# A change to a kernel

A Trainium2 kernel in Tile for eight cores. Each change is traced through the code before it is run; then its result is given, and at the end why.

## The reference

~~~python
import jax, jax.numpy as jnp
from jax import lax
import numpy as np
D_MODEL = 1024
BATCH = 1
SEQ = 2048
DEPTH = 1
HEAD_DIM = 64
MIX_WIDTH = D_MODEL
FOURIER_WIDTH = MIX_WIDTH // 2
ATTN_WIDTH = MIX_WIDTH - FOURIER_WIDTH
N_FOURIER_GROUPS = FOURIER_WIDTH // HEAD_DIM
N_SLOTS = ATTN_WIDTH // HEAD_DIM
DILATED_CONFIGS = ((128, 1), (512, 4), (2048, 16))
N_CFG = len(DILATED_CONFIGS)
N_ATTN_HEADS = N_SLOTS * N_CFG
QKV_WIDTH = N_ATTN_HEADS * HEAD_DIM
IN_WIDTH = 2 * FOURIER_WIDTH + 3 * QKV_WIDTH + ATTN_WIDTH
SPLIT_POINTS = tuple(int(p) for p in np.cumsum([FOURIER_WIDTH, FOURIER_WIDTH, QKV_WIDTH, QKV_WIDTH, QKV_WIDTH]))
NORM_EPS = 1e-6
MASK_VALUE = -1e30
kernel_name = "hymba_fnet_longnet_encoder_block"
def alibi_slopes(n):
    return 2.0 ** (-8.0 * jnp.arange(1, n + 1, dtype=jnp.float32) / n)
def rms_norm(t, w):
    t32 = t.astype(jnp.float32)
    return t32 * lax.rsqrt(jnp.mean(t32 * t32, axis=-1, keepdims=True) + NORM_EPS) * w.astype(jnp.float32)
def dilated_window_attention(q, k, v, window, dilation, slopes):
    B, S, H, DH = q.shape
    radius = window // (2 * dilation)
    blk = radius
    L = S // dilation
    N = B * dilation
    nb = -(-L // blk)
    Lp = nb * blk
    def to_sub(t):
        return t.reshape(B, L, dilation, H, DH).transpose(0, 2, 1, 3, 4).reshape(N, L, H, DH)
    qs, ks, vs = to_sub(q), to_sub(k), to_sub(v)
    qb = jnp.pad(qs, ((0, 0), (0, Lp - L), (0, 0), (0, 0))).reshape(N, nb, blk, H, DH)
    pad_kv = ((0, 0), (blk, Lp - L + blk), (0, 0), (0, 0))
    kp = jnp.pad(ks, pad_kv).reshape(N, nb + 2, blk, H, DH)
    vp = jnp.pad(vs, pad_kv).reshape(N, nb + 2, blk, H, DH)
    kb = jnp.concatenate([kp[:, :-2], kp[:, 1:-1], kp[:, 2:]], axis=2)
    vb = jnp.concatenate([vp[:, :-2], vp[:, 1:-1], vp[:, 2:]], axis=2)
    scores = jnp.einsum('nbqhd,nbkhd->nbhqk', qb, kb)
    a = jnp.arange(blk)[:, None]
    c = jnp.arange(3 * blk)[None, :]
    rel = c - blk - a
    key_pos = jnp.arange(nb)[:, None, None] * blk - blk + c[None]
    valid = (jnp.abs(rel)[None] <= radius) & (key_pos >= 0) & (key_pos < L)
    dist = (jnp.abs(rel) * dilation).astype(jnp.float32)
    bias = -slopes[:, None, None] * dist[None]
    scores = jnp.where(valid[None, :, None], scores + bias[None, None], MASK_VALUE)
    m = jnp.max(scores, axis=-1, keepdims=True)
    p = jnp.exp(scores - m)
    s = jnp.sum(p, axis=-1, keepdims=True)
    o = jnp.einsum('nbhqk,nbkhd->nbqhd', p / s, vb)
    lse = (m + jnp.log(s))[..., 0].transpose(0, 1, 3, 2)
    o = o.reshape(N, Lp, H, DH)[:, :L].reshape(B, dilation, L, H, DH).transpose(0, 2, 1, 3, 4).reshape(B, S, H, DH)
    lse = lse.reshape(N, Lp, H)[:, :L].reshape(B, dilation, L, H).transpose(0, 2, 1, 3).reshape(B, S, H)
    return o, lse
def setup_float32(seed: int = 0) -> dict:
    key = jax.random.key(0)
    ks = jax.random.split(key, 7)
    x = jax.random.normal(ks[0], (BATCH, SEQ, D_MODEL), jnp.float32)
    norm_w = 1.0 + 0.02 * jax.random.normal(ks[1], (D_MODEL,), jnp.float32)
    w_in = jax.random.normal(ks[2], (D_MODEL, IN_WIDTH), jnp.float32) * D_MODEL ** -0.5
    q_norm_w = 1.0 + 0.02 * jax.random.normal(ks[3], (N_ATTN_HEADS, HEAD_DIM), jnp.float32)
    k_norm_w = 1.0 + 0.02 * jax.random.normal(ks[4], (N_ATTN_HEADS, HEAD_DIM), jnp.float32)
    w_fourier = jax.random.normal(ks[5], (N_FOURIER_GROUPS, HEAD_DIM, HEAD_DIM), jnp.float32) * HEAD_DIM ** -0.5
    w_out = jax.random.normal(ks[6], (MIX_WIDTH, D_MODEL), jnp.float32) * MIX_WIDTH ** -0.5
    return {"x": x, "norm_w": norm_w, "w_in": w_in, "q_norm_w": q_norm_w,
            "k_norm_w": k_norm_w, "w_fourier": w_fourier, "w_out": w_out}
def reference_float32(x, norm_w, w_in, q_norm_w, k_norm_w, w_fourier, w_out):
    B, S, _ = x.shape
    slopes = alibi_slopes(N_SLOTS)
    h = x.astype(jnp.float32)
    for _layer in range(DEPTH):
        hn = rms_norm(h, norm_w)
        proj = hn @ w_in.astype(jnp.float32)
        u_f, g_f, q, k, v, g_a = jnp.split(proj, SPLIT_POINTS, axis=-1)
        u_f = u_f.reshape(B, S, N_FOURIER_GROUPS, HEAD_DIM)
        f = jnp.fft.fft2(u_f, axes=(1, 3), norm="ortho").real.astype(jnp.float32)
        f = jnp.einsum('bsgc,gcd->bsgd', f, w_fourier.astype(jnp.float32)).reshape(B, S, FOURIER_WIDTH)
        y_f = f * jax.nn.silu(g_f)
        q = rms_norm(q.reshape(B, S, N_ATTN_HEADS, HEAD_DIM), q_norm_w) * HEAD_DIM ** -0.5
        k = rms_norm(k.reshape(B, S, N_ATTN_HEADS, HEAD_DIM), k_norm_w)
        v = v.reshape(B, S, N_ATTN_HEADS, HEAD_DIM)
        outs, lses = [], []
        for c, (window, dilation) in enumerate(DILATED_CONFIGS):
            sl = slice(c * N_SLOTS, (c + 1) * N_SLOTS)
            o_c, lse_c = dilated_window_attention(q[:, :, sl], k[:, :, sl], v[:, :, sl], window, dilation, slopes)
            outs.append(o_c)
            lses.append(lse_c)
        alpha = jax.nn.softmax(jnp.stack(lses, axis=0), axis=0)
        o = jnp.sum(alpha[..., None] * jnp.stack(outs, axis=0), axis=0).reshape(B, S, ATTN_WIDTH)
        y_a = o * jax.nn.silu(g_a)
        mixed = jnp.concatenate([y_f, y_a], axis=-1) @ w_out.astype(jnp.float32)
        h = h + mixed
    return h.astype(x.dtype)
_drawn_inputs = setup_float32
def setup_float32(seed=0):
    import zlib
    import numpy as np
    out = dict(_drawn_inputs(seed))
    spreads = {}
    factors = {'norm_w': 5.991, 'q_norm_w': 8.0, 'k_norm_w': 8.0}
    for name, (base, spread) in spreads.items():
        noise = np.random.default_rng([zlib.crc32(name.encode()), seed]).standard_normal(out[name].shape)
        drawn = base * np.exp(spread * noise) if base else spread * noise
        out[name] = __import__('jax').numpy.asarray(drawn.astype(out[name].dtype))
    for name, factor in factors.items():
        out[name] = (out[name] * factor).astype(out[name].dtype)
    return out
def setup_inputs():
    return {k: jnp.asarray(v).astype(jnp.bfloat16) for k, v in setup_float32(0).items()}
def reference(**inputs):
    out = reference_float32(**{k: v.astype(jnp.float32) for k, v in inputs.items()})
    return jax.tree.map(lambda v: v.astype(jnp.bfloat16), out)
~~~

## The kernel

This version passes the check below.

~~~python
import math
import ml_dtypes
import numpy as np
import concourse.bass as bass
from concourse import mybir
from concourse.libnrt import PhysicalAddress
from concourse.replica_groups import get_dma_mask_from_physical, logical_to_physical_core_id
BF = mybir.dt.bfloat16
FH = mybir.dt.float16
F32 = mybir.dt.float32
ACT = mybir.ActivationFunctionType
OP = mybir.AluOpType
GROUPS = [list(range(8))]
NEG = -1e30
def input_shard_spec():
    return {}
def _tables():
    p = np.arange(128)
    t = {}
    q = np.arange(128)[:, None]
    k = np.arange(256)[None, :] - 64
    rel = np.abs(k - q)
    bias = np.zeros((8, 128, 1664), np.float32)
    for s in range(8):
        for c, dil in enumerate((1, 4)):
            for v in range(3):
                b = np.where(rel <= 64, -(2.0 ** -(s + 1)) * dil * rel, NEG)
                if v == 1:
                    b[:, :64] = NEG
                if v == 2:
                    b[:, 192:] = NEG
                bias[s, :, c * 768 + v * 256:c * 768 + (v + 1) * 256] = b
        r3 = np.abs(q - np.arange(128)[None])
        bias[s, :, 1536:1664] = np.where(r3 <= 64, -(2.0 ** -(s + 1)) * 16 * r3, NEG)
    t["bias"] = bias
    cols = []
    at = {}
    def add(name, a):
        at[name] = (sum(c.shape[1] for c in cols), a.shape[1])
        cols.append(a.astype(np.float32))
    eye = np.eye(128)
    add("eye", eye)
    add("pair", ((p % 64)[:, None] == (p % 64)[None]) / 1024.0)
    add("ones", np.kron(np.eye(2), np.ones((64, 64))) / 64.0)
    add("f1m", (p // 16)[:, None] == np.arange(8)[None])
    add("f1r", (p % 16)[:, None] == np.arange(16)[None])
    add("f2m", (p // 4)[:, None] == np.arange(32)[None])
    add("f2r", (p % 4)[:, None] == np.arange(4)[None])
    add("b1m", (p % 8)[:, None] == np.arange(8)[None])
    add("b1r", (p // 8)[:, None] == np.arange(16)[None])
    add("b2m", (p % 32)[:, None] == np.arange(32)[None])
    add("b2r", (p // 32)[:, None] == np.arange(4)[None])
    kl, r = p // 16, p % 16
    k2, klc = p // 8, p % 8
    same = kl[:, None] == klc[None]
    ang = 2 * np.pi * r[:, None] * k2[None] / 16
    add("bc", np.cos(ang) * same)
    add("bs", np.sin(ang) * same)
    c64 = np.arange(64)
    a64 = 2 * np.pi * np.outer(c64, c64) / 64
    dd = np.zeros((128, 128))
    dd[:64, :64] = np.cos(a64)
    dd[:64, 64:] = -np.sin(a64)
    add("dd", dd)
    t["const"] = np.concatenate(cols, 1)
    t["at"] = at
    i = np.arange(128)
    ft = np.zeros((128, 16, 2, 128))
    for r_ in range(16):
        a = 2 * np.pi * ((16 * i + r_)[:, None] * i[None]) / 2048
        ft[:, r_, 0] = np.cos(a)
        ft[:, r_, 1] = np.sin(a)
    t["ft"] = ft
    return t
def kernel(tc, ins, outs):
    nc = tc.nc
    x = ins["x"][0]
    out = outs[0][0]
    w_in, w_out = ins["w_in"], ins["w_out"]
    T = _tables()
    bf = ml_dtypes.bfloat16
    d_bias = nc.inline_tensor(T["bias"].astype(bf), name="c_bias")
    d_const = nc.inline_tensor(T["const"].astype(bf), name="c_const")
    d_ft = nc.inline_tensor(T["ft"].astype(bf), name="c_ft")
    at = T["at"]
    ncst = T["const"].shape[1]
    d_turn = nc.dram_tensor("d_turn", [128, 16, 128], BF)
    d_v = nc.dram_tensor("d_v", [2560, 256], BF)
    with tc.sbuf_pool(name="sb", bufs=1) as sb, tc.sbuf_pool(name="wk", bufs=2) as wk, \
            tc.psum_pool(name="ps", bufs=3) as ps, tc.psum_pool(name="ps1", bufs=1) as ps1, \
            tc.psum_pool(name="ps2", bufs=2) as ps2:
        nc.scalar.add_instruction(mybir.InstLoadActFuncSet(
            name=nc.get_next_instruction_name(), engine=mybir.EngineType.Activation, act_func_set_id=6))
        pid = nc.sync.partition_id()
        def mm(*a, **k):
            tc.keep_in_program_order(nc.tensor.matmul(*a, **k))
        def tp(*a):
            tc.keep_in_program_order(nc.tensor.transpose(*a))
        xo = sb.tile([128, 4, 512], BF, name="xo")
        xv = x.rearrange("(j c i) (h f) -> c j h i f", j=4, c=8, h=2)
        def load_x(j):
            nc.sync.dma_start(out=xo[:, j, :], in_=xv[bass.ds(pid, 1), j].rearrange("a h i f -> (a h) i f"))
        cst = sb.tile([128, ncst], BF, name="cst")
        nc.scalar.dma_start(out=cst[:], in_=d_const[:, :])
        nwr = sb.tile([8, 128], BF, name="nwr")
        nc.scalar.dma_start(out=nwr[:], in_=ins["norm_w"].rearrange("(k p) -> k p", p=128))
        def C(name):
            a, n = at[name]
            return cst[:, a:a + n]
        eye = C("eye")
        def load_w(tile, slot, g):
            nc.sync.dma_start(
                out=tile[:, :, slot * 64:(slot + 1) * 64],
                in_=w_in.rearrange("(k p) f -> p k f", p=128)[:, :, bass.ds(pid * 64 + g * 512, 64)],
            )
        wt = {n: sb.tile([128, 8, 128], BF, name="w" + n) for n in "ABCG"}
        wv = sb.tile([128, 8, 256], BF, name="wv")
        bias = sb.tile([128, 1664], BF, name="bias")
        load_x(0)
        for i, g in enumerate((2, 3, 5, 6, 4, 7)):
            load_w(wt["ABC"[i // 2]], i % 2, g)
            if i in (1, 2, 3):
                load_x(i)
        hwr = sb.tile([1, 6, 64], BF, name="hwr")
        for i, n in enumerate(("q_norm_w", "k_norm_w")):
            nc.sync.dma_start(out=hwr[0:1, 3 * i:3 * i + 3, :], in_=ins[n].rearrange("(c s) d -> s c d", c=3)[bass.ds(pid, 1)])
        def load_rest(after):
            for t in (wv[0:1, 0, 0:256:64], bias[0:1, 0:1], wt["G"][0:1, 0, 0:128:64], ft[0:1, 0, 0, 0:1], wfg[0:1, 0:1], zero[0:1, 0, 0:1]):
                nc.vector.tensor_copy(out=t, in_=after.to_broadcast([1, t.shape[1]]))
            for a in (0, 2304):
                nc.sync.dma_start(out=d_v[a:a + 256, :].rearrange("(a p) c -> p a c", p=128), in_=zero[:])
            nc.sync.dma_start(out=bias[:], in_=d_bias[bass.ds(pid, 1), :, :].rearrange("a p f -> (a p) f"))
            for i, g in enumerate((8, 9, 10, 0)):
                load_w(wv, i, g)
            load_w(wt["G"], 0, 1)
            load_w(wt["G"], 1, 11)
            nc.sync.dma_start(out=ft[:], in_=d_ft[:, :, :, :])
            nc.sync.dma_start(out=wfg[:], in_=ins["w_fourier"][bass.ds(pid, 1), :, :].rearrange("a p f -> (a p) f"))
        wfg = sb.tile([64, 64], BF, name="wfg")
        zero = sb.tile([128, 2, 256], BF, name="zero")
        nc.gpsimd.memset(zero[:], 0.0)
        ft = sb.tile([128, 16, 2, 128], BF, name="ft", tag="t8")
        eps = sb.tile([128, 1], F32, name="eps")
        nc.vector.memset(eps[:], 1e-6)
        one = sb.tile([1, 1], BF, name="one")
        nc.vector.memset(one[:], 1.0)
        pw = ps1.tile([128, 8], F32, name="pw", tag="misc")
        mm(pw[:], lhsT=nwr[:], rhs=eye[0:8, 0:8], start=True, stop=True)
        nw = sb.tile([128, 8], F32, name="nw")
        nc.vector.tensor_copy(out=nw[:], in_=pw[:])
        hn = sb.tile([128, 4, 8, 512], FH, name="hn", tag="t32")
        pair = sb.tile([128, 128], F32, name="pair")
        nc.vector.tensor_copy(out=pair[:], in_=C("pair"))
        eyeh = sb.tile([128, 128], FH, name="eyeh")
        nc.vector.tensor_copy(out=eyeh[:], in_=eye)
        ss = sb.tile([128, 4], F32, name="ss")
        rs = sb.tile([128, 4], F32, name="rs")
        lnx = sb.tile([128, 4], F32, name="lnx")
        mine = sb.tile([128, 4, 8, 64], FH, name="mine", tag="t4a")
        with tc.collective(replica_groups=GROUPS, shared_outs=[hn[:]], sems=4) as cc:
            def pin(ins):
                tc.keep_in_program_order(ins)
            def square(j):
                sq = wk.tile([128, 512], F32, name="xsq", tag="wa")
                pin(nc.vector.tensor_tensor_reduce(
                    out=sq[:], in0=xo[:, j, :], in1=xo[:, j, :], scale=1.0, scalar=0.0, op0=OP.mult, op1=OP.add,
                    accum_out=ss[:, j:j + 1]))
            def normalise(j):
                pm = ps1.tile([128, 1], F32, name="pm", tag="misc")
                mm(pm[:], lhsT=pair[:], rhs=ss[:, j:j + 1], start=True, stop=True)
                nc.scalar.activation(out=lnx[:, j:j + 1], in_=pm[:], func=ACT.Ln, bias=eps[:, 0:1])
                nc.scalar.activation(out=rs[:, j:j + 1], in_=lnx[:, j:j + 1], func=ACT.Exp, scale=-0.5)
                xs = wk.tile([128, 512], FH, name="xs")
                pin(nc.vector.tensor_scalar(out=xs[:], in0=xo[:, j, :], scalar1=rs[:, j:j + 1], scalar2=None, op0=OP.mult))
                pt = ps.tile([128, 4, 128], FH, name="pt", tag="mm")
                for k in range(4):
                    tp(pt[:, k, :], xs[:, k * 128:(k + 1) * 128], eyeh[:])
                return pt
            def send(j, pt):
                pin(nc.vector.tensor_tensor(
                    out=mine[:, j].rearrange("p (h k) t -> p k h t", h=2), in0=pt[:].rearrange("p k (h t) -> p k h t", h=2),
                    in1=nw[:].rearrange("p (h k) -> p k h", h=2).unsqueeze(3).to_broadcast([128, 4, 2, 64]), op=OP.mult))
                inc = cc.remote_dma_broadcast_einops(
                    hn[:, j], mine[:, j].rearrange("p k t -> p (k t)"), remote_sem=cc.sems[j], repeat="R p f -> S p R f")
                cc.wait_inc(cc.sems[j], inc, acquire=[hn[:, j]])
            square(0)
            for j in range(4):
                pt = normalise(j)
                if j < 3:
                    square(j + 1)
                send(j, pt)
        load_rest(mine[0:1, 3, 0, 0:1])
        hw = sb.tile([128, 3], F32, name="hw")
        def head_weights():
            ph = ps1.tile([128, 3], F32, name="ph", tag="misc")
            for a in range(3):
                for h in range(2):
                    i = (0, 1, 3, 4, 2, 5)[2 * a + h]
                    mm(ph[h * 64:(h + 1) * 64, a:a + 1], lhsT=hwr[0:1, i, :], rhs=one[:], start=True, stop=True)
            nc.vector.tensor_copy(out=hw[:], in_=ph[:])
            nc.vector.tensor_scalar(out=hw[:, 0:1], in0=ph[:, 0:1], scalar1=0.125, scalar2=None, op0=OP.mult)
            nc.vector.tensor_scalar(out=hw[0:64, 2:3], in0=ph[0:64, 2:3], scalar1=0.125, scalar2=None, op0=OP.mult)
        def hview(j):
            return hn[:, j].rearrange("p c (k t) -> p c k t", k=8)
        nat = sb.tile([128, 8, 2048], FH, name="nat", tag="big")
        natv = nat[:].rearrange("p k (j c t) -> p j k c t", j=4, c=8)
        for j in range(4):
            nc.vector.tensor_copy(out=natv[:, j], in_=hview(j).rearrange("p c k t -> p k c t"))
        qk = sb.tile([128, 2048 + 2 * 2560 + 4096], FH, name="qk", tag="qk")
        q12 = qk[:, 0:2048]
        k1 = qk[:, 2048:4608]
        k2 = qk[:, 4608:7168]
        q3 = qk[:, 7168:9216]
        k3 = qk[:, 9216:11264]
        tc.keep_in_program_order(nc.gpsimd.memset(k1[64:128, :], 0.0))
        tc.keep_in_program_order(nc.gpsimd.memset(k2[0:64, :], 0.0))
        tc.keep_in_program_order(nc.gpsimd.memset(k3[64:128, :], 0.0))
        for k, lo in ((k1, 0), (k2, 64)):
            tc.keep_in_program_order(nc.gpsimd.memset(k[lo:lo + 64, 0:256], 0.0))
            tc.keep_in_program_order(nc.gpsimd.memset(k[lo:lo + 64, 2304:2560], 0.0))
        P1 = sb.tile([128, 16, 256], BF, name="P1")
        P2 = sb.tile([128, 16, 256], BF, name="P2")
        P3 = sb.tile([128, 16, 128], BF, name="P3")
        nm = sb.tile([128, 48], F32, name="nm")
        mb = sb.tile([128, 48], BF, name="mb")
        def soft(P, col, nk, bias_at, pS, idx):
            S = wk.tile([128, 256], F32, name="S", tag="S", bufs=4)
            nc.vector.tensor_tensor_reduce(
                out=S[:, 0:nk], in0=pS[:, 0:nk], in1=bias[:, bias_at:bias_at + nk], scale=-1.0, scalar=3e38,
                op0=OP.add, op1=OP.min, accum_out=nm[:, col:col + 1])
            nc.scalar.activation(out=P[:, idx, :], in_=S[:, 0:nk], func=ACT.Exp, scale=-1.0, bias=nm[:, col:col + 1])
        def att1(b):
            pS = ps2.tile([128, 256], F32, name="pS", tag="S")
            mm(pS[:], lhsT=q12[:, b * 128:(b + 1) * 128], rhs=k1[:, 192 + b * 128:448 + b * 128], start=True, stop=True)
            soft(P1, b, 256, {0: 256, 15: 512}.get(b, 0), pS, b)
        def att2(j, r4):
            pS = ps2.tile([128, 256], F32, name="pS", tag="S")
            q0 = j * 512 + r4
            mm(pS[:], lhsT=q12[:, q0:q0 + 509:4], rhs=k2[:, q0:q0 + 1021:4], start=True, stop=True)
            soft(P2, 16 + j * 4 + r4, 256, 768 + {0: 256, 3: 512}.get(j, 0), pS, j * 4 + r4)
        def att3(r):
            pS = ps2.tile([128, 256], F32, name="pS", tag="S")
            mm(pS[:, 0:128], lhsT=q3[:, r::16], rhs=k3[:, r::16], start=True, stop=True)
            soft(P3, 32 + r, 128, 1536, pS, r)
        def proj(wn, j, mid=None):
            pp = ps.tile([128, 512], F32, name="pp", tag="mm")
            for k in range(8):
                if k == 6 and mid:
                    mid()
                mm(pp[:], lhsT=wt[wn][:, k, :], rhs=hview(j)[:, :, k, :], start=(k == 0), stop=(k == 7))
            return pp
        ones_b = C("ones")
        def finish(j, a, pp, sq):
            pn = ps1.tile([128, 512], F32, name="pn", tag="misc")
            mm(pn[:], lhsT=ones_b, rhs=sq[:], start=True, stop=True)
            ln = wk.tile([128, 512], F32, name="ln", tag="wb")
            nc.scalar.activation(out=ln[:], in_=pn[:], func=ACT.Ln, bias=eps[:, 0:1])
            rr = wk.tile([128, 512], F32, name="rr", tag="wc")
            nc.scalar.activation(out=rr[:], in_=ln[:], func=ACT.Exp, scale=-0.5)
            t0 = j * 512
            parts = [
                [(q12[:, t0:t0 + 512], 0, 128)],
                [(k1[0:64, 256 + t0:768 + t0], 0, 64), (k2[64:128, 256 + t0:768 + t0], 64, 128)],
                [(q3[:, t0:t0 + 512], 0, 128), (k3[0:64, t0:t0 + 512], 64, 128)],
            ][a]
            for dst, lo, hi in parts:
                nc.vector.scalar_tensor_tensor(
                    out=dst, in0=pp[lo:hi, :], scalar=hw[lo:hi, a:a + 1], in1=rr[lo:hi, :], op0=OP.mult, op1=OP.mult)
        todo = []
        def score():
            if todo:
                f, *args = todo.pop(0)
                f(*args)
        prev = []
        def last():
            while prev:
                finish(*prev.pop(0))
        V1 = sb.tile([128, 17, 128], BF, name="V1")
        V2 = sb.tile([128, 20, 128], BF, name="V2")
        V3 = sb.tile([128, 16, 128], BF, name="V3")
        U = sb.tile([128, 16, 64], BF, name="U")
        for v in (V1, V2, V3):
            tc.keep_in_program_order(nc.gpsimd.memset(v[:, :, 0:64], 1.0))
        VS = sb.tile([128, 16, 256], BF, name="VS", tag="vs")
        pv = None
        def value(i, slots):
            nonlocal pv
            if i % 2 == 0:
                pv = ps2.tile([128, 2, 256], F32, name="pv", tag="O")
            for k in range(8):
                if k == 3:
                    last()
                if k in slots:
                    score()
                mm(pv[:, i % 2, :], lhsT=nat[:, k, i * 128:i * 128 + 128], rhs=wv[:, k, :], start=(k == 0), stop=(k == 7))
            if i % 2:
                nc.vector.tensor_copy(out=VS[:, i - 1:i + 1, :], in_=pv[:])
            if i % 4 == 3:
                t0 = 256 + (i // 4) * 512
                nc.sync.dma_start(out=d_v[t0:t0 + 512, :].rearrange("(b p) c -> p b c", p=128), in_=VS[:, i - 3:i + 1, :])
        for j in range(4):
            for a, wn in enumerate("ABC"):
                pp = proj(wn, j, last if j == 0 else score)
                sq = wk.tile([128, 512], BF, name="sq")
                nc.scalar.activation(out=sq[:], in_=pp[:], func=ACT.Square)
                prev.append((j, a, pp, sq))
                if j == 0 and a == 0:
                    head_weights()
                if j:
                    value(4 * (j - 1) + a, (6,))
            if j:
                value(4 * j - 1, (3, 6))
            todo += [(att1, b) for b in range(4 * j - 1, 4 * j + 3) if b >= 0]
            if j:
                todo += [(att2, j - 1, r4) for r4 in range(4)]
        todo += [(att1, 15)] + [(att2, 3, r4) for r4 in range(4)] + [(att3, r) for r in range(16)]
        for i in range(12, 16):
            value(i, (2, 4, 6))
        d_mid = d_v[256:2304, :].rearrange("(p r) c -> p r c", r=16)
        nc.sync.dma_start(out=U[:], in_=d_mid[:, :, 192:256])
        nc.sync.dma_start(out=V1[:, :, 64:128], in_=d_v[192:2368, 0:64].rearrange("(b p) c -> p b c", p=128))
        for j in range(5):
            nc.sync.dma_start(out=V2[:, j * 4:j * 4 + 4, 64:128], in_=d_v[j * 512:j * 512 + 512, 64:128].rearrange("(p r) c -> p r c", r=4))
        nc.sync.dma_start(out=V3[:, :, 64:128], in_=d_mid[:, :, 128:192])
        wo = sb.tile([128, 8, 1024], BF, name="wo", tag="qk")
        wov = w_out.rearrange("(s g d) f -> s d g f", s=2, d=64)
        for s in range(2):
            tc.keep_in_program_order(nc.sync.dma_start(out=wo[s * 64:(s + 1) * 64, :, :], in_=wov[s]))
        sg = sb.tile([128, 4, 512], BF, name="sg")
        gh = sb.tile([128, 4, 512], BF, name="gh")
        def gate(j, slots=()):
            pp = ps.tile([128, 512], F32, name="pp", tag="mm")
            for k in range(8):
                if k in slots:
                    score()
                mm(pp[:], lhsT=wt["G"][:, k, :], rhs=hview(j)[:, :, k, :], start=(k == 0), stop=(k == 7))
            nc.vector.tensor_copy(out=gh[:, j, :], in_=pp[:])
        def silu(j):
            e1 = wk.tile([128, 512], F32, name="e1", tag="wa")
            nc.scalar.activation(out=e1[:], in_=gh[:, j, :], func=ACT.Exp, scale=-1.0)
            e2 = wk.tile([128, 512], F32, name="e2", tag="wb")
            nc.scalar.activation(out=e2[:], in_=e1[:], func=ACT.Ln, bias=1.0)
            e3 = wk.tile([128, 512], F32, name="e3", tag="wc")
            nc.scalar.activation(out=e3[:], in_=e2[:], func=ACT.Exp, scale=-1.0)
            nc.gpsimd.tensor_tensor(out=sg[:, j, :], in0=gh[:, j, :], in1=e3[:], op=OP.mult)
        gate(0, (0, 1, 3, 4, 6, 7))
        gate(1, (0, 1, 3, 4, 6, 7))
        nc.vector.tensor_scalar(out=mb[:, 0:32], in0=nm[:, 0:32], scalar1=-1.0, scalar2=None, op0=OP.mult)
        l1 = sb.tile([128, 16, 8], BF, name="l1")
        nc.vector.tensor_tensor(
            out=l1[:], in0=mb[:, 0:16].unsqueeze(2).to_broadcast([128, 16, 8]),
            in1=C("f1m").unsqueeze(1).to_broadcast([128, 16, 8]), op=OP.mult)
        l2 = sb.tile([128, 4, 4, 32], BF, name="l2")
        for r4 in range(4):
            nc.vector.tensor_tensor(
                out=l2[:, r4], in0=mb[:, 16 + r4:32:4].unsqueeze(2).to_broadcast([128, 4, 32]),
                in1=C("f2m").unsqueeze(1).to_broadcast([128, 4, 32]), op=OP.mult)
        pl = ps1.tile([128, 2, 16], F32, name="pl", tag="misc")
        mm(pl[:, 0, :], lhsT=l1[:].rearrange("p b i -> p (b i)"), rhs=C("f1r"), start=True, stop=False, skip_group_check=True)
        for r4 in range(4):
            mm(pl[:, 1, r4::4], lhsT=l2[:, r4].rearrange("p j i -> p (j i)"), rhs=C("f2r"), start=False, stop=(r4 == 3), skip_group_check=True)
        while todo:
            score()
        nc.vector.tensor_scalar(out=mb[:, 32:48], in0=nm[:, 32:48], scalar1=-1.0, scalar2=None, op0=OP.mult)
        mt = sb.tile([128, 16], F32, name="mt")
        nc.vector.tensor_tensor(out=mt[:], in0=pl[:, 0, :], in1=mb[:, 32:48], op=OP.max)
        M = sb.tile([128, 16], BF, name="M")
        nc.vector.tensor_tensor(out=M[:], in0=pl[:, 1, :], in1=mt[:], op=OP.max)
        b1 = sb.tile([128, 8, 16], BF, name="b1")
        nc.vector.tensor_tensor(
            out=b1[:], in0=M[:].unsqueeze(1).to_broadcast([128, 8, 16]),
            in1=C("b1m").unsqueeze(2).to_broadcast([128, 8, 16]), op=OP.mult)
        b2 = sb.tile([128, 4, 32, 4], BF, name="b2")
        for r4 in range(4):
            nc.vector.tensor_tensor(
                out=b2[:, r4], in0=M[:, r4::4].unsqueeze(1).to_broadcast([128, 32, 4]),
                in1=C("b2m").unsqueeze(2).to_broadcast([128, 32, 4]), op=OP.mult)
        G = sb.tile([128, 16, 128], BF, name="G", tag="t4b")
        def fourier1(g):
            pg = ps.tile([128, 4, 2, 64], F32, name="pg", tag="mm")
            for b in range(4):
                r = g * 4 + b
                for z in range(2):
                    mm(pg[:, b, z, :], lhsT=ft[:, r, z, :], rhs=U[:, r, :], start=True, stop=True)
            e = nc.scalar.copy if g % 2 else nc.vector.tensor_copy
            e(out=G[:, g * 4:(g + 1) * 4, :], in_=pg[:].rearrange("p b z c -> p b (z c)"))
            if g % 2:
                nc.sync.dma_start(out=d_turn[:, g * 4 - 4:g * 4 + 4, :], in_=G[:, g * 4 - 4:g * 4 + 4, :])
        pwm = ps1.tile([128, 64], F32, name="pwm", tag="misc")
        mm(pwm[:], lhsT=C("dd")[0:64, :], rhs=wfg[:], start=True, stop=True)
        wm = sb.tile([128, 64], BF, name="wm")
        nc.vector.tensor_scalar(out=wm[:], in0=pwm[:], scalar1=1.0 / math.sqrt(2048 * 64), scalar2=None, op0=OP.mult)
        for g in range(4):
            fourier1(g)
        GT = sb.tile([128, 16, 192], BF, name="GT", tag="t6")
        d_kl = d_turn.rearrange("(kh kl) r c -> (kl r) kh c", kl=8)
        for h in range(2):
            nc.sync.dma_start(out=GT[:, h * 8:h * 8 + 8, 64:192], in_=d_kl[:, h * 8:h * 8 + 8, :])
        gate(2)
        pb = ps1.tile([128, 2, 16], F32, name="pb", tag="misc")
        mm(pb[:, 0, :], lhsT=b1[:].rearrange("p i r -> p (i r)"), rhs=C("b1r"), start=True, stop=False, skip_group_check=True)
        for r4 in range(4):
            mm(pb[:, 1, r4::4], lhsT=b2[:, r4].rearrange("p i q -> p (i q)"), rhs=C("b2r"), start=False, stop=(r4 == 3), skip_group_check=True)
        dm = sb.tile([128, 48], F32, name="dm")
        nc.vector.scalar_tensor_tensor(
            out=dm[:, 0:32], in0=nm[:, 0:32], scalar=-1.0, in1=pb[:].rearrange("p a b -> p (a b)"), op0=OP.mult, op1=OP.subtract)
        nc.vector.scalar_tensor_tensor(
            out=dm[:, 32:48], in0=nm[:, 32:48], scalar=-1.0, in1=M[:], op0=OP.mult, op1=OP.subtract)
        wc = sb.tile([128, 48], F32, name="wc")
        nc.scalar.activation(out=wc[:], in_=dm[:], func=ACT.Exp)
        gate(3)
        def scale(P, i, col, eng):
            w = wc[:, col:col + 1]
            if eng == "A":
                nc.scalar.activation(out=P[:, i, :], in_=P[:, i, :], func=ACT.Copy, scale=w)
            else:
                e = nc.vector if eng == "D" else nc.gpsimd
                e.tensor_scalar(out=P[:, i, :], in0=P[:, i, :], scalar1=w, scalar2=None, op0=OP.mult)
        for i in range(16):
            scale(P3, i, 32 + i, "D")
        for i in range(16):
            scale(P1, i, i, "D")
            scale(P2, i, 16 + i, "AAGAGAAG"[i % 8])
        PT = sb.tile([128, 80, 128], BF, name="PT", tag="big")
        P1T = PT[:, 0:32].rearrange("p (b h) q -> p b h q", h=2)
        P2T = PT[:, 32:64].rearrange("p (b h) q -> p b h q", h=2)
        P3T = PT[:, 64:80]
        n = nb = 0
        def evac(dst, src):
            nonlocal n
            n += 1
            if n % 2:
                nc.vector.tensor_copy(out=dst, in_=src)
            else:
                nc.scalar.copy(out=dst, in_=src)
        def bank(shape):
            nonlocal nb
            nb += 1
            return ps2.tile(shape, BF, name="pT", tag="SO"[nb % 2])
        def trans3(g):
            pt = bank([128, 8, 128])
            for b in range(8):
                tp(pt[:, b, :], P3[:, g * 8 + b, :], eye)
            evac(P3T[:, g * 8:(g + 1) * 8, :], pt[:])
        def trans(g):
            for P, PTx in ((P1, P1T), (P2, P2T)):
                pt = bank([128, 4, 2, 128])
                for b in range(4):
                    for h in range(2):
                        tp(pt[:, b, h, :], P[:, g * 4 + b, h * 128:(h + 1) * 128], eye)
                evac(PTx[:, g * 4:(g + 1) * 4], pt[:])
        for j in range(4):
            silu(j)
        trans3(0)
        trans3(1)
        nc.vector.tensor_scalar(out=GT[:, :, 0:64], in0=GT[:, :, 128:192], scalar1=-1.0, scalar2=None, op0=OP.mult)
        for g in range(4):
            trans(g)
        PQ = sb.tile([128, 2048], BF, name="PQ", tag="t4b")
        for be in range(4):
            pq = ps.tile([128, 512], F32, name="pq", tag="mm")
            pqv = pq[:].rearrange("p (k2 h kl) -> p k2 h kl", k2=16, h=4)
            for h in range(4):
                kh = 4 * be + h
                for z, (lo, tab) in enumerate(((64, "bc"), (0, "bs"))):
                    mm(pqv[:, :, h, :], lhsT=GT[:, kh, lo:lo + 128], rhs=C(tab).rearrange("p (k2 kl) -> p k2 kl", k2=16),
                                     start=(h == 0 and z == 0), stop=(h == 3 and z == 1), skip_group_check=True)
            nc.vector.tensor_copy(out=PQ[:].rearrange("p (k2 g f) -> p g k2 f", k2=16, g=4)[:, be], in_=pq[:].rearrange("p (k2 f) -> p k2 f", k2=16))
        y = sb.tile([128, 4, 512], BF, name="y", tag="vs")
        for j in range(4):
            pf = ps.tile([64, 512], F32, name="pf", tag="mm")
            mm(pf[:], lhsT=wm[:], rhs=PQ[:, j * 512:(j + 1) * 512], start=True, stop=True)
            nc.vector.tensor_tensor(out=y[0:64, j, :], in0=pf[:], in1=sg[0:64, j, :], op=OP.mult)
        yg = sb.tile([128, 4, 8, 64], BF, name="yg", tag="t8")
        fin = sb.tile([128, 4, 512], BF, name="fin", tag="t4a")
        allo = sb.tile([128, 4, 8, 512], BF, name="allo", tag="t32")
        outv = out.rearrange("(j c i) f -> j i c f", j=4, c=8)
        with tc.collective(replica_groups=GROUPS, shared_outs=[yg[:], allo[:]], sems=8) as cc:
            def pv(j):
                po = ps2.tile([128, 512], F32, name="po", tag="O")
                ops = []
                for r in range(16):
                    ops.append((po[:, r::16], V3[:, r, :], P3T[:, r, j * 32:(j + 1) * 32]))
                for b in range(4):
                    for h in range(2):
                        ops.append((po[:, b * 128:(b + 1) * 128], V1[:, 4 * j + b + h, :], P1T[:, 4 * j + b, h, :]))
                for r4 in range(4):
                    for h in range(2):
                        ops.append((po[:, r4::4], V2[:, (j + h) * 4 + r4, :], P2T[:, 4 * j + r4, h, :]))
                for i, (o_, l_, r_) in enumerate(ops):
                    mm(o_, lhsT=l_, rhs=r_, start=(i == 0), stop=(i == len(ops) - 1), skip_group_check=True)
                ld = wk.tile([64, 512], F32, name="ld", tag="wb")
                nc.scalar.activation(out=ld[:], in_=po[0:64, :], func=ACT.Ln)
                rd = wk.tile([128, 512], F32, name="rd", tag="wc")
                nc.scalar.activation(out=rd[64:128, :], in_=ld[:], func=ACT.Exp, scale=-1.0)
                ya = wk.tile([128, 512], F32, name="ya", tag="wa")
                nc.vector.tensor_tensor(out=ya[64:128, :], in0=po[64:128, :], in1=rd[64:128, :], op=OP.mult)
                nc.vector.tensor_tensor(out=y[64:128, j, :], in0=ya[64:128, :], in1=sg[64:128, j, :], op=OP.mult)
                inc = cc.remote_dma_broadcast_einops(
                    yg[:, j], y[:, j, :].rearrange("p (c t) -> p c t", c=8), remote_sem=cc.sems[j], rearrange="R p S f -> S p R f")
                cc.wait_inc(cc.sems[j], inc, acquire=[yg[:, j]])
            def project(j):
                pr = ps.tile([128, 512], F32, name="pr", tag="mm")
                for R in range(8):
                    for h in range(2):
                        mm(pr[h * 64:(h + 1) * 64, :], lhsT=yg[:, j, R, :], rhs=wo[:, R, h * 512:(h + 1) * 512],
                                         start=(R == 0), stop=(R == 7), skip_group_check=True)
                nc.vector.tensor_tensor(out=fin[:, j, :], in0=pr[:], in1=xo[:, j, :], op=OP.add)
                for arm in tc.SwitchCoreId([mybir.EngineType.Pool]):
                    base = arm.logical - arm.logical % 8
                    rank = arm.logical % 8
                    phys = [logical_to_physical_core_id(base + r, arm.node_id_4) for r in range(8)]
                    root = PhysicalAddress.from_phys(phys[0], node_id=arm.node_id_4)
                    if rank:
                        cc.remote_dma(
                            allo[:, j, rank, :], fin[:, j, :], remote_sem=cc.sems[4 + j], pid=root.pnc, routing_id=root.rid,
                            dma_engine_mask=get_dma_mask_from_physical(phys[rank], phys[0]))
                    else:
                        n = sum(get_dma_mask_from_physical(p_, phys[0]).bit_count() for p_ in phys[1:])
                        cc.wait_inc(cc.sems[4 + j], n, acquire=[allo[:, j]])
            for step in (pv, 0), (pv, 1), (pv, 2), (project, 0), (pv, 3), (project, 1), (project, 2), (project, 3):
                step[0](step[1])
        with tc.If(pid == 0):
            for j in range(4):
                for h in range(2):
                    nc.sync.dma_start(out=outv[j, :, 0, h * 512:(h + 1) * 512], in_=fin[h * 64:(h + 1) * 64, j, :])
                    nc.sync.dma_start(out=outv[j, :, 1:8, h * 512:(h + 1) * 512], in_=allo[h * 64:(h + 1) * 64, j, 1:8])
~~~

## The check

Each version is built for the chip and then run in the instruction-level simulator with its race detector on. The run must end, and the outputs must be finite and agree with the reference within bounds. A version can fail by a data race, a semaphore race, a deadlock, NaN or inf, wrong values, a read of memory that it has not written, or a refusal by the build. The simulator fills memory that was never written with NaN and refuses most reads of bytes that still belong to an earlier tile. Tile gives a tile its slot at its first write; tiles of one tag take their slots in the order in which the code first writes them, while other ready work may be reordered; a deadlock over slots is found when the kernel is built.

## Change 1, to the kernel above

~~~diff
--- before.py
+++ after.py
@@ -298,34 +298,29 @@
             if i % 4 == 3:
                 t0 = 256 + (i // 4) * 512
                 nc.sync.dma_start(out=d_v[t0:t0 + 512, :].rearrange("(b p) c -> p b c", p=128), in_=VS[:, i - 3:i + 1, :])
+        def mid():
+            last()
+            score()
         for j in range(4):
             for a, wn in enumerate("ABC"):
-                pp = proj(wn, j, last if j == 0 else score)
+                pp = proj(wn, j, mid)
                 sq = wk.tile([128, 512], BF, name="sq")
                 nc.scalar.activation(out=sq[:], in_=pp[:], func=ACT.Square)
                 prev.append((j, a, pp, sq))
                 if j == 0 and a == 0:
                     head_weights()
-                if j:
-                    value(4 * (j - 1) + a, (6,))
-            if j:
-                value(4 * j - 1, (3, 6))
             todo += [(att1, b) for b in range(4 * j - 1, 4 * j + 3) if b >= 0]
             if j:
                 todo += [(att2, j - 1, r4) for r4 in range(4)]
         todo += [(att1, 15)] + [(att2, 3, r4) for r4 in range(4)] + [(att3, r) for r in range(16)]
-        for i in range(12, 16):
-            value(i, (2, 4, 6))
+        for i in range(16):
+            value(i, (2, 4, 6) if i % 2 else (4, 6))
         d_mid = d_v[256:2304, :].rearrange("(p r) c -> p r c", r=16)
         nc.sync.dma_start(out=U[:], in_=d_mid[:, :, 192:256])
         nc.sync.dma_start(out=V1[:, :, 64:128], in_=d_v[192:2368, 0:64].rearrange("(b p) c -> p b c", p=128))
         for j in range(5):
             nc.sync.dma_start(out=V2[:, j * 4:j * 4 + 4, 64:128], in_=d_v[j * 512:j * 512 + 512, 64:128].rearrange("(p r) c -> p r c", r=4))
         nc.sync.dma_start(out=V3[:, :, 64:128], in_=d_mid[:, :, 128:192])
-        wo = sb.tile([128, 8, 1024], BF, name="wo", tag="qk")
-        wov = w_out.rearrange("(s g d) f -> s d g f", s=2, d=64)
-        for s in range(2):
-            tc.keep_in_program_order(nc.sync.dma_start(out=wo[s * 64:(s + 1) * 64, :, :], in_=wov[s]))
         sg = sb.tile([128, 4, 512], BF, name="sg")
         gh = sb.tile([128, 4, 512], BF, name="gh")
         def gate(j, slots=()):
@@ -337,14 +332,15 @@
             nc.vector.tensor_copy(out=gh[:, j, :], in_=pp[:])
         def silu(j):
             e1 = wk.tile([128, 512], F32, name="e1", tag="wa")
-            nc.scalar.activation(out=e1[:], in_=gh[:, j, :], func=ACT.Exp, scale=-1.0)
+            tc.keep_in_program_order(nc.scalar.activation(out=e1[:], in_=gh[:, j, :], func=ACT.Exp, scale=-1.0))
             e2 = wk.tile([128, 512], F32, name="e2", tag="wb")
             nc.scalar.activation(out=e2[:], in_=e1[:], func=ACT.Ln, bias=1.0)
             e3 = wk.tile([128, 512], F32, name="e3", tag="wc")
             nc.scalar.activation(out=e3[:], in_=e2[:], func=ACT.Exp, scale=-1.0)
             nc.gpsimd.tensor_tensor(out=sg[:, j, :], in0=gh[:, j, :], in1=e3[:], op=OP.mult)
-        gate(0, (0, 1, 3, 4, 6, 7))
-        gate(1, (0, 1, 3, 4, 6, 7))
+        while todo:
+            score()
+        gate(0)
         nc.vector.tensor_scalar(out=mb[:, 0:32], in0=nm[:, 0:32], scalar1=-1.0, scalar2=None, op0=OP.mult)
         l1 = sb.tile([128, 16, 8], BF, name="l1")
         nc.vector.tensor_tensor(
@@ -359,8 +355,7 @@
         mm(pl[:, 0, :], lhsT=l1[:].rearrange("p b i -> p (b i)"), rhs=C("f1r"), start=True, stop=False, skip_group_check=True)
         for r4 in range(4):
             mm(pl[:, 1, r4::4], lhsT=l2[:, r4].rearrange("p j i -> p (j i)"), rhs=C("f2r"), start=False, stop=(r4 == 3), skip_group_check=True)
-        while todo:
-            score()
+        gate(1)
         nc.vector.tensor_scalar(out=mb[:, 32:48], in0=nm[:, 32:48], scalar1=-1.0, scalar2=None, op0=OP.mult)
         mt = sb.tile([128, 16], F32, name="mt")
         nc.vector.tensor_tensor(out=mt[:], in0=pl[:, 0, :], in1=mb[:, 32:48], op=OP.max)
@@ -375,6 +370,31 @@
             nc.vector.tensor_tensor(
                 out=b2[:, r4], in0=M[:, r4::4].unsqueeze(1).to_broadcast([128, 32, 4]),
                 in1=C("b2m").unsqueeze(2).to_broadcast([128, 32, 4]), op=OP.mult)
+        pb = ps1.tile([128, 2, 16], F32, name="pb", tag="misc")
+        mm(pb[:, 0, :], lhsT=b1[:].rearrange("p i r -> p (i r)"), rhs=C("b1r"), start=True, stop=False, skip_group_check=True)
+        for r4 in range(4):
+            mm(pb[:, 1, r4::4], lhsT=b2[:, r4].rearrange("p i q -> p (i q)"), rhs=C("b2r"), start=False, stop=(r4 == 3), skip_group_check=True)
+        dm = sb.tile([128, 48], F32, name="dm")
+        nc.vector.scalar_tensor_tensor(
+            out=dm[:, 0:32], in0=nm[:, 0:32], scalar=-1.0, in1=pb[:].rearrange("p a b -> p (a b)"), op0=OP.mult, op1=OP.subtract)
+        nc.vector.scalar_tensor_tensor(
+            out=dm[:, 32:48], in0=nm[:, 32:48], scalar=-1.0, in1=M[:], op0=OP.mult, op1=OP.subtract)
+        wc = sb.tile([128, 48], F32, name="wc")
+        nc.scalar.activation(out=wc[:], in_=dm[:], func=ACT.Exp)
+        def scale(P, i, col, eng):
+            w = wc[:, col:col + 1]
+            if eng == "A":
+                nc.scalar.activation(out=P[:, i, :], in_=P[:, i, :], func=ACT.Copy, scale=w)
+            else:
+                e = nc.vector if eng == "D" else nc.gpsimd
+                e.tensor_scalar(out=P[:, i, :], in0=P[:, i, :], scalar1=w, scalar2=None, op0=OP.mult)
+        for i in range(16):
+            scale(P3, i, 32 + i, "DA"[i % 2])
+        for i in range(16):
+            scale(P1, i, i, "D")
+            scale(P2, i, 16 + i, "GAGD"[i % 4])
+        gate(2)
+        gate(3)
         G = sb.tile([128, 16, 128], BF, name="G", tag="t4b")
         def fourier1(g):
             pg = ps.tile([128, 4, 2, 64], F32, name="pg", tag="mm")
@@ -396,31 +416,10 @@
         d_kl = d_turn.rearrange("(kh kl) r c -> (kl r) kh c", kl=8)
         for h in range(2):
             nc.sync.dma_start(out=GT[:, h * 8:h * 8 + 8, 64:192], in_=d_kl[:, h * 8:h * 8 + 8, :])
-        gate(2)
-        pb = ps1.tile([128, 2, 16], F32, name="pb", tag="misc")
-        mm(pb[:, 0, :], lhsT=b1[:].rearrange("p i r -> p (i r)"), rhs=C("b1r"), start=True, stop=False, skip_group_check=True)
-        for r4 in range(4):
-            mm(pb[:, 1, r4::4], lhsT=b2[:, r4].rearrange("p i q -> p (i q)"), rhs=C("b2r"), start=False, stop=(r4 == 3), skip_group_check=True)
-        dm = sb.tile([128, 48], F32, name="dm")
-        nc.vector.scalar_tensor_tensor(
-            out=dm[:, 0:32], in0=nm[:, 0:32], scalar=-1.0, in1=pb[:].rearrange("p a b -> p (a b)"), op0=OP.mult, op1=OP.subtract)
-        nc.vector.scalar_tensor_tensor(
-            out=dm[:, 32:48], in0=nm[:, 32:48], scalar=-1.0, in1=M[:], op0=OP.mult, op1=OP.subtract)
-        wc = sb.tile([128, 48], F32, name="wc")
-        nc.scalar.activation(out=wc[:], in_=dm[:], func=ACT.Exp)
-        gate(3)
-        def scale(P, i, col, eng):
-            w = wc[:, col:col + 1]
-            if eng == "A":
-                nc.scalar.activation(out=P[:, i, :], in_=P[:, i, :], func=ACT.Copy, scale=w)
-            else:
-                e = nc.vector if eng == "D" else nc.gpsimd
-                e.tensor_scalar(out=P[:, i, :], in0=P[:, i, :], scalar1=w, scalar2=None, op0=OP.mult)
-        for i in range(16):
-            scale(P3, i, 32 + i, "D")
-        for i in range(16):
-            scale(P1, i, i, "D")
-            scale(P2, i, 16 + i, "AAGAGAAG"[i % 8])
+        wo = sb.tile([128, 8, 1024], BF, name="wo", tag="qk")
+        wov = w_out.rearrange("(s g d) f -> s d g f", s=2, d=64)
+        for s in range(2):
+            tc.keep_in_program_order(nc.sync.dma_start(out=wo[s * 64:(s + 1) * 64, :, :], in_=wov[s]))
         PT = sb.tile([128, 80, 128], BF, name="PT", tag="big")
         P1T = PT[:, 0:32].rearrange("p (b h) q -> p b h q", h=2)
         P2T = PT[:, 32:64].rearrange("p (b h) q -> p b h q", h=2)
~~~

### Trace

1. Hunks in order.
 - A new `mid()` runs `last()` then `score()`, and every `proj` gets it.
 - All `value` calls leave the j loop and follow it: 16 calls, slots `(2, 4, 6)` for odd i and `(4, 6)` for even i. This touches ps2 tags "S" and "O", ps1 "misc", VS, d_v and todo.
 - The wo tile (tag "qk") and its two DMAs move down below the GT loads.
 - `silu`'s first activation is pinned.
 - `while todo` moves above gate(0); gate(0) and gate(1) lose their slots; gate(1) follows the pl matmuls.
 - pb, dm, wc and the scales move above G, with gate(2) and gate(3) after them. P3 scaling becomes "DA", P2 scaling "GAGD".
 - The old copies of these blocks go.

2. Do scores read q and k only after the code that writes them? At j=0 todo is empty, so the three `mid` calls only finish. a=0 finds prev empty, a=1 runs finish(0,0), a=2 runs finish(0,1). finish(0,2) stays in prev. After j=0, `range(-1, 3)` with b>=0 gives att1 0, 1, 2.
 - j=1, a=0: `last()` runs finish(0,2), then att1(0) reads `q12[:, 0:128]` and `k1[:, 192:448]`. finish(0,1) wrote k1 columns 256..767, and the memset of `k[lo:lo + 64, 0:256]` wrote the pad. att1(2) reads k1 448..703, inside that range.
 - The j=1 pops use up all three. Then att1 3..6 and att2(0, 0..3) enter, 8 in all.
 - j=2 pops att1 3, 4, 5. att1(5) reads k1 832..1087, which is t up to 831, written by finish(1,1) in the middle of j=1, a=2. Five remain, eight enter: 13.
 - j=3 pops att1(6), att2(0,0) and att2(0,1). att2(0,1) reads k2 columns 1..1021, t below 768, also from j=1. Ten remain.
 - att1 11..14 and att2(2) make 18; the tail adds 1+4+16, making 39.
 No score in the j loop precedes its producer.

3. Does the value loop drain the list, and is finish(3,2) early enough? Slots are 8 x 3 + 8 x 2 = 40 against 39. In value(0), `if k == 3: last()` comes before the first slot, k=4, so finish(3,2) writes q3 and k3 before any score of this loop. The first pops are att2(0,2) and att2(0,3), which need only j<=1. att1(15) reads k1 2112..2367: finish(3,1) covers up to 2303, and the memset 2304:2560 covers the rest. The att3 calls come last. `while todo` then finds an empty list, and all 48 columns of nm have a writer before mb reads them.

4. Can the pending pp, sq and pn tie up slots? `prev` holds one entry. While pp of the next proj accumulates, the previous pp is live until finish: two of three "mm" slots. sq has two wk slots and one pending use. pn is the single "misc" slot; its `mm` in the middle of proj waits for sq on ScalarE, which waits for the previous pp, already complete earlier in the pinned PE order. The former pn is released by its Ln, which needs nothing from a later matmul. ph at j=0, a=0 is copied out by VectorE before pn of finish(0,0), and hwr comes by DMA. No cycle appears.

5. Are pS and pv safe when interleaved? pS uses tag "S" with 2 slots and pv tag "O" with 2, separate banks. Banks total 3 + 1 + 4 = 8, unchanged. In pv, the odd half's start=True clears written-bits for the whole bank, but the even half already has k=7 issued, and matmuls land in issue order, so its finished data stays: the Trainium skill's PSUM page says first_mm clears bits and not data. VectorE copies both halves after i odd. First pair 0,1, middle pair 6,7, last pair 14,15 all follow this.

6. d_v and VS: i=3, 7, 11, 15 store rows from 256, 768, 1280, 1792, 512 rows each, ending at 2304. U, V1, V2 and V3 loads stand after them in the code, so the DRAM reads have traced producers. The zero pads come from load_rest. This closes on `t0 = 256 + (i // 4) * 512`.

7. wo takes the slot of qk. Its last qk readers are the scores, all issued in step 3, and the wo DMA now stands further behind. Readers of wo are only in `project`, much later. Nothing between used wo. PT takes "big" from nat, whose last readers are value(15)'s matmuls, before any transpose.

8. Order of "misc": pl, pb, pwm where it was pl, pwm, pb. pl is read by mt and M; pb's matmuls need b1 and b2, which need M. So pl is free once M has run. pb is read by dm, then pwm may write. PE order is gate(0), pl, gate(1), pb, gate(2), gate(3), fourier1 and pwm. Does the pl group wait on anything later? l1 and l2 need mb from nm, all scored. mt needs `mb[:, 32:48]`, written just above it. Acyclic. pb's accumulation uses start=True on half 0 and start=False into disjoint columns of half 1: bits there were cleared over the bank, so the first write overwrites, and the four r4 column sets are disjoint.

9. Names and operands. `wc`, `dm` and `scale` are defined before use in the moved block; M, b1, b2 and nm come earlier. `C("b1r")` is constant. `"DA"[i % 2]` gives ScalarE Copy with a per-partition fp32 scale, SBUF to SBUF; the ScalarE page allows a pointer scale, and Copy is in every table set. `"GAGD"[i % 4]` gives GpSimd tensor_scalar on SBUF only, so no PSUM is touched. Each P row is scaled once: P3 16, P1 16, P2 16, with columns 32+i, i and 16+i. Scaling follows its Exp in soft and precedes the transposes.

10. Are the gates all run before silu? gate(0..3) each fill one gh column block, and the silu loop remains before trans3. hn's last reader is gate(3), before allo. Its pp tiles take "mm" slots released by the VectorE copy to gh; pg follows. fourier1 needs U, ft and wfg; G (t4b) precedes PQ as before.

11. Pinning e1 in silu: could this lock ScalarE? e1(j) needs gh and a "wa" slot. e1(2) needs e1(0) released by e2(0), which depends only on e1(0) and a "wb" slot whose former ln is read by an earlier Exp. The four pinned instructions follow each other in code order, and their producers are all earlier. Whether the pin also binds other engines is not printed; even a global chain runs wo DMAs, e1, then transposes, all forward in code. Closed.

12. `def mid()` shares a name with proj's parameter only, which shadows it harmlessly. `pv` stays nonlocal until the later def replaces it, after all value calls. No tile grows or is added, so SBUF is unchanged.

13. Weighing: every moved read has its writer earlier, the count 39 fits 40 slots, and slot orders run forward. The riskiest new access is a score inside proj, reading q12 and k1 just after a deferred finish; `last()` before `score()` in `mid` together with the FIFO todo closes it. The residual doubt is the unseen behaviour of the ScalarE pin. The forecast is a pass.

Verdict before the run: it passes the check (chance of passing: 88 in 100).

### Result

The version passed the check.

## Why change 1 passed

A near version gave wrong values:

~~~text
AssertionError: relative error 3.795304e-02 > 2e-2
assert 0.03795304312757598 < 0.02
~~~

From that version to this one (the hunks that bear on the fault; 2 others are left out):

~~~diff
--- before.py
+++ after.py
@@ -370,4 +371,29 @@
                 out=b2[:, r4], in0=M[:, r4::4].unsqueeze(1).to_broadcast([128, 32, 4]),
                 in1=C("b2m").unsqueeze(2).to_broadcast([128, 32, 4]), op=OP.mult)
+        pb = ps1.tile([128, 2, 16], F32, name="pb", tag="misc")
+        mm(pb[:, 0, :], lhsT=b1[:].rearrange("p i r -> p (i r)"), rhs=C("b1r"), start=True, stop=False, skip_group_check=True)
+        for r4 in range(4):
+            mm(pb[:, 1, r4::4], lhsT=b2[:, r4].rearrange("p i q -> p (i q)"), rhs=C("b2r"), start=False, stop=(r4 == 3), skip_group_check=True)
+        dm = sb.tile([128, 48], F32, name="dm")
+        nc.vector.scalar_tensor_tensor(
+            out=dm[:, 0:32], in0=nm[:, 0:32], scalar=-1.0, in1=pb[:].rearrange("p a b -> p (a b)"), op0=OP.mult, op1=OP.subtract)
+        nc.vector.scalar_tensor_tensor(
+            out=dm[:, 32:48], in0=nm[:, 32:48], scalar=-1.0, in1=M[:], op0=OP.mult, op1=OP.subtract)
+        wc = sb.tile([128, 48], F32, name="wc")
+        nc.scalar.activation(out=wc[:], in_=dm[:], func=ACT.Exp)
+        def scale(P, i, col, eng):
+            w = wc[:, col:col + 1]
+            if eng == "A":
+                nc.scalar.activation(out=P[:, i, :], in_=P[:, i, :], func=ACT.Copy, scale=w)
+            else:
+                e = nc.vector if eng == "D" else nc.gpsimd
+                e.tensor_scalar(out=P[:, i, :], in0=P[:, i, :], scalar1=w, scalar2=None, op0=OP.mult)
+        for i in range(16):
+            scale(P3, i, 32 + i, "DA"[i % 2])
+        for i in range(16):
+            scale(P1, i, i, "D")
+            scale(P2, i, 16 + i, "GAGD"[i % 4])
+        gate(2)
+        gate(3)
         G = sb.tile([128, 16, 128], BF, name="G", tag="t4b")
         def fourier1(g):
@@ -391,87 +417,8 @@
         for h in range(2):
             nc.sync.dma_start(out=GT[:, h * 8:h * 8 + 8, 64:192], in_=d_kl[:, h * 8:h * 8 + 8, :])
-        pb = ps1.tile([128, 2, 16], F32, name="pb", tag="misc")
-        mm(pb[:, 0, :], lhsT=b1[:].rearrange("p i r -> p (i r)"), rhs=C("b1r"), start=True, stop=False, skip_group_check=True)
-        for r4 in range(4):
-            mm(pb[:, 1, r4::4], lhsT=b2[:, r4].rearrange("p i q -> p (i q)"), rhs=C("b2r"), start=False, stop=(r4 == 3), skip_group_check=True)
-        dm = sb.tile([128, 48], F32, name="dm")
-        nc.vector.scalar_tensor_tensor(
-            out=dm[:, 0:32], in0=nm[:, 0:32], scalar=-1.0, in1=pb[:].rearrange("p a b -> p (a b)"), op0=OP.mult, op1=OP.subtract)
-        nc.vector.scalar_tensor_tensor(
-            out=dm[:, 32:48], in0=nm[:, 32:48], scalar=-1.0, in1=M[:], op0=OP.mult, op1=OP.subtract)
-        wc = sb.tile([128, 48], F32, name="wc")
-        nc.scalar.activation(out=wc[:], in_=dm[:], func=ACT.Exp)
-        gate(2)
-        gate(3)
         wo = sb.tile([128, 8, 1024], BF, name="wo", tag="qk")
         wov = w_out.rearrange("(s g d) f -> s d g f", s=2, d=64)
         for s in range(2):
             tc.keep_in_program_order(nc.sync.dma_start(out=wo[s * 64:(s + 1) * 64, :, :], in_=wov[s]))
-        def scale(P, i, col, eng):
-            w = wc[:, col:col + 1]
-            if eng == "A":
-                nc.scalar.activation(out=P[:, i, :], in_=P[:, i, :], func=ACT.Copy, scale=w)
-            else:
-                e = nc.vector if eng == "D" else nc.gpsimd
-                e.tensor_scalar(out=P[:, i, :], in0=P[:, i, :], scalar1=w, scalar2=None, op0=OP.mult)
-        for i in range(16):
-            scale(P3, i, 32 + i, "DA"[i % 2])
-        for i in range(16):
-            scale(P1, i, i, "D")
-            scale(P2, i, 16 + i, "GAGD"[i % 4])
-        PT = sb.tile([128, 80, 128], BF, name="PT", tag="big")
-        P1T = PT[:, 0:32].rearrange("p (b h) q -> p b h q", h=2)
-        P2T = PT[:, 32:64].rearrange("p (b h) q -> p b h q", h=2)
-        P3T = PT[:, 64:80]
-        n = nb = 0
-        def evac(dst, src):
-            nonlocal n
-            n += 1
-            if n % 2:
-                nc.vector.tensor_copy(out=dst, in_=src)
-            else:
-                nc.scalar.copy(out=dst, in_=src)
-        def bank(shape):
-            nonlocal nb
-            nb += 1
-            return ps2.tile(shape, BF, name="pT", tag="SO"[nb % 2])
-        def trans3(g):
-            pt = bank([128, 8, 128])
-            for b in range(8):
-                tp(pt[:, b, :], P3[:, g * 8 + b, :], eye)
-            evac(P3T[:, g * 8:(g + 1) * 8, :], pt[:])
-        def trans(g):
-            for P, PTx in ((P1, P1T), (P2, P2T)):
-                pt = bank([128, 4, 2, 128])
-                for b in range(4):
-                    for h in range(2):
-                        tp(pt[:, b, h, :], P[:, g * 4 + b, h * 128:(h + 1) * 128], eye)
-                evac(PTx[:, g * 4:(g + 1) * 4], pt[:])
-        gate(1)
-        gate(2)
-        pb = ps1.tile([128, 2, 16], F32, name="pb", tag="misc")
-        mm(pb[:, 0, :], lhsT=b1[:].rearrange("p i r -> p (i r)"), rhs=C("b1r"), start=True, stop=False, skip_group_check=True)
-        for r4 in range(4):
-            mm(pb[:, 1, r4::4], lhsT=b2[:, r4].rearrange("p i q -> p (i q)"), rhs=C("b2r"), start=False, stop=(r4 == 3), skip_group_check=True)
-        dm = sb.tile([128, 48], F32, name="dm")
-        nc.vector.scalar_tensor_tensor(
-            out=dm[:, 0:32], in0=nm[:, 0:32], scalar=-1.0, in1=pb[:].rearrange("p a b -> p (a b)"), op0=OP.mult, op1=OP.subtract)
-        nc.vector.scalar_tensor_tensor(
-            out=dm[:, 32:48], in0=nm[:, 32:48], scalar=-1.0, in1=M[:], op0=OP.mult, op1=OP.subtract)
-        wc = sb.tile([128, 48], F32, name="wc")
-        nc.scalar.activation(out=wc[:], in_=dm[:], func=ACT.Exp)
-        gate(3)
-        def scale(P, i, col, eng):
-            w = wc[:, col:col + 1]
-            if eng == "A":
-                nc.scalar.activation(out=P[:, i, :], in_=P[:, i, :], func=ACT.Copy, scale=w)
-            else:
-                e = nc.vector if eng == "D" else nc.gpsimd
-                e.tensor_scalar(out=P[:, i, :], in0=P[:, i, :], scalar1=w, scalar2=None, op0=OP.mult)
-        for i in range(16):
-            scale(P3, i, 32 + i, "D")
-        for i in range(16):
-            scale(P1, i, i, "D")
-            scale(P2, i, 16 + i, "AAGAGAAG"[i % 8])
         PT = sb.tile([128, 80, 128], BF, name="PT", tag="big")
         P1T = PT[:, 0:32].rearrange("p (b h) q -> p b h q", h=2)
~~~

The rule comes from the code: `scale` overwrites P in place with `in_=P[:, i, :]` and `out=P[:, i, :]`, so each row must pass through it once. Softmax rows are exponentials relative to each configuration's own maximum; `wc`, the Exp of `dm`, brings them to the common M. The move was the easiest place to break this, because the scaling block had to leave its old site when it arrived at the new one. The passing version keeps one loop pair, with `"DA"[i % 2]` and `"GAGD"[i % 4]`.

The near version has two. After its first pair it rebuilds `pb`, `dm` and `wc` from unchanged `nm` and M, so the weights are the same, and runs `scale(P3, i, 32 + i, "D")` and its companions again. Every row is multiplied by w twice. The denominators in `po[0:64, :]` come from the same P, so a common factor cancels, but the three configurations are mixed by squared weights. Values stay finite, which fits `relative error 3.795304e-02 > 2e-2`; the message names no line. The near version's repeated `gate` calls rewrite the same `gh` values and are likely harmless.

The other risk, a score reading q or k too early, is closed by `last()` before `score()` in `mid` and by the k == 3 call in `value`.

The trace in hindsight. The forecast was right. Step 9 decided it: "Each P row is scaled once: P3 16, P1 16, P2 16" holds on recount, and it is what the near version breaks. The todo counts in steps 2 and 3 (3, 8, 13, 18, 39 scores, 40 slots) also hold.

Step 8 is false in "gate(3), fourier1 and pwm": the `pwm` matmul is printed before the loop that calls `fourier1`, so the order is gate(3), pwm, fourier1. Its conclusion stands, since pwm still follows the reads of pb by `dm` in code. Step 10 is false in "fourier1 needs U, ft and wfg": `fourier1` reads only `ft` and `U`, and `wfg` is read by the `pwm` matmul; nothing in the verdict depends on it, since `load_rest` fills `wfg` far earlier.

Step 11 rested partly on a guess about what the pin orders; the pass settles that this build finds no deadlock there, and nothing about the chip.

To carry over. When a block that updates a buffer in place is moved, count its occurrences in the result: an in-place scale left at both sites applies the weight twice and gives finite wrong values.
